# A change to a kernel

A Trainium2 kernel in raw Bass. Each change is traced through the code before it is run; then its result is given, and at the end why.

## The inputs

From the reference program:

~~~python
D_MODEL = 1024
BATCH = 1
SEQ = 512
DEPTH = 2
CHUNK = 64
N_A_LAYERS = DEPTH // 2
N_B_LAYERS = DEPTH - N_A_LAYERS
RET_HEADS = 8
RET_QK_DIM = D_MODEL // RET_HEADS
RET_V_DIM = 2 * RET_QK_DIM
RET_QK_WIDTH = RET_HEADS * RET_QK_DIM
RET_WIDTH = RET_HEADS * RET_V_DIM
RET_IN_WIDTH = 2 * RET_QK_WIDTH + 2 * RET_WIDTH
DIFF_HEADS = 8
DIFF_HEAD_DIM = D_MODEL // (2 * DIFF_HEADS)
DIFF_V_DIM = 2 * DIFF_HEAD_DIM
DIFF_QK_WIDTH = DIFF_HEADS * 2 * DIFF_HEAD_DIM
DIFF_WIDTH = DIFF_HEADS * DIFF_V_DIM
DIFF_IN_WIDTH = DIFF_QK_WIDTH + DIFF_WIDTH
KV_WIDTH = DIFF_QK_WIDTH + DIFF_WIDTH
ROPE_THETA = 10000.0
Q_BLOCK = 128
EPS = 1e-6
DEPTH_2 = 1
N_META = 16
D_FF = 2816
MLA_HEADS = 8
MLA_Q_RANK = 256
MLA_KV_RANK = 128
MLA_NOPE = 64
MLA_ROPE = 32
MLA_V = 64
GDN_HEADS = 8
GDN_DK = 64
GDN_DV = 64
CONV_K = 4
D_IN = sum(SPLITS)
GDN_CONV_CH = 2 * GDN_HEADS * GDN_DK + GDN_HEADS * GDN_DV
_drawn_inputs = setup_inputs
def setup_inputs(seed=0):
    out = dict(first_inputs(seed))
    for name, value in second_inputs(seed + 1).items():
        if name != "x":
            out[name + "_2"] = value
    return out
def setup_inputs(seed=0):
    import zlib
    import numpy as np
    out = dict(_drawn_inputs(seed))
    spreads = {}
    factors = {'kv_norm': 2.83,
     'lam_k1': 8.0,
     'lam_q2': 8.0,
     'sub_norm_b': 4.951,
     'ffn1_norm_2': 8.0,
     'mix_norm_2': 7.84,
     'q_norm_2': 8.0,
     'kv_norm_2': 23.967,
     'gdn_norm_2': 25.793,
     'ffn2_norm_2': 27.308,
     'final_norm_2': 8.171}
    for name, (base, spread) in spreads.items():
        noise = np.random.default_rng([zlib.crc32(name.encode()), seed]).standard_normal(out[name].shape)
        drawn = base * np.exp(spread * noise) if base else spread * noise
        out[name] = __import__('jax').numpy.asarray(drawn.astype(out[name].dtype))
    for name, factor in factors.items():
        out[name] = (out[name] * factor).astype(out[name].dtype)
    return out
~~~

## The kernel

This version passes the check below. Parts that the changes do not touch are left out, as marked.

~~~python
from contextlib import ExitStack
import numpy as np
import concourse.bass as bass
from concourse import mybir
F32 = mybir.dt.float32
F32R = mybir.dt.float32r
ALU = mybir.AluOpType
ACT = mybir.ActivationFunctionType
AX = mybir.AxisListType
P = 128
D = 1024
KC = D // P
SEQ = 512
META = 16
TOK = META + SEQ
HALF = TOK // 2
NT = SEQ // P
# ... lines 18 to 25 left out
MLA_NOPE, MLA_ROPE, MLA_V = 64, 32, 64
# ... lines 27 to 31 left out
UCOL = 256
UNIT = KC * UCOL
RAWS = 4
SPLITS = 3
# ... lines 36 to 60 left out
class Job:
    def __init__(self, units, at, fold=1, chunks=None, kc=KC, spread_after=None, ticks=None):
        self.units, self.fold, self.size, self.spread_after = units, fold, kc * UCOL, spread_after
        self.unit0, self.chunk0, self.tick0 = at
        self.end = (self.unit0 + units,
                    self.chunk0 + (2 * units // fold if chunks is None else chunks) + (spread_after is not None),
                    self.tick0 + (ticks or chunks or 2 * units))
def build(nc, A, out):
    ctx = ExitStack()
    with ctx:
# ... lines 71 to 76 stand in the diff
            at = ends[after] if over is None else starts[over]
            assert at + size <= LAST, (name, at + size - LAST)
            starts[name], ends[name] = at, at + size
            return nc.alloc_sbuf_tensor_at(name, list(shape), dt, offset=at)
        RES = place("residual", [P, KC, TOK], None)
        UH = place("u_hi", [P, KC, TOK], "residual", F32R)
        UL = place("u_lo", [P, KC, TOK], "u_hi", F32R)
        RAW = place("w_raw", [P, RAWS, UNIT], "u_lo")
        WH = place("w_hi", [P, SPLITS, UNIT], "w_raw", F32R)
        WL = place("w_lo", [P, RAWS, UNIT], None, F32R, over="w_raw")
# ... lines 87 to 90 left out
        SUMSQ = place("sumsq", [P, TOK], "ones")
        SQ = place("sq", [P, 2, TOK], "sumsq")
        TMP = place("tmp", [P, 2, TOK], "sq")
        SG = place("sg", [P, 2, TOK], "tmp")
        GAINS = place("gains", [P, P], "sg")
        GROW = place("gain_rows", [P, P], None, over="sumsq")
        STAT = place("stat", [P, 3, 8], "gains")
# ... lines 98 to 100 left out
        RSTD = place("rstd", [P, 8], "var_eps")
        MHALF = place("minus_half", [P, 8], "rstd")
# ... lines 103 to 116 left out
        X0 = place("x_rows", [P, NT, D], None, over="ret_v")
        M0 = place("meta_rows", [META, D], "x_rows")
# ... lines 119 to 133 left out
        RSUM = place("inv_sum", [P, 3, NT, 2], "exp_sum")
        COEF = place("coef", [P, 2], "inv_sum")
        SSQ = place("ssq", [P, NT], "coef")
# ... lines 137 to 212 left out
        PS = ctx.enter_context(nc.psum_tensor("ps", [P, 8, 512], F32))
        s_ident, s_ones, s_meta, s_gain0, s_gain, s_rope, s_w0, x_squared = [
# ... lines 215 to 217 left out
        rows_turned, rows_kept0, x_turned, x_kept = [
            sem(n) for n in ("rows_turned", "gains_kept", "x_turned", "x_kept")]
        raw_in = [sem(f"raw_in{i}") for i in range(RAWS)]
        hi_done, lo_done = sem("w_hi_done"), sem("w_lo_done")
        raw_half, hi_half, lo_half = sem("w_half_in"), sem("w_hi_half_done"), sem("w_lo_half_done")
# ... lines 223 to 230 left out
        t_done, uh_done, ul_done = sem("scaled_done"), sem("u_hi_done"), sem("u_lo_done")
# ... lines 232 to 295 left out
        j_ret_qk, j_ret_v, j_ret_gate = job(8), job(8), job(8, chunks=0)
# ... lines 297 to 315 left out
        for jb in (j_latent, j_delta):
# ... lines 317 to 368 left out
        SEQ_COLS, ALL_COLS, PLAIN = slice(META, TOK), slice(0, TOK), slice(0, SEQ)
# ... lines 370 to 386 left out
        def gain(name, k):
            return GAINS[:, gain_of[name] + k:gain_of[name] + k + 1]
# ... lines 389 to 455 left out
        FILL, FILL_BANKS, FILL_CHUNKS = 3 * KC, [6, 7], 2 * j_fill.units
# ... lines 457 to 542 left out
        def joined(ap, size, which):
            if len(ap.shape) == 2:
# ... lines 545 to 560 left out
        @block.sync
        def _(sp):
            sp.dma_start(IDENT[:, :], c_ident).then_inc(s_ident, 16)
            half = KC // 2 * UCOL
            for n, s in enumerate((raw_in[0], s_w0)):
                for t in range(2 * n, 2 * n + 2):
# ... lines 567 to 572 stand in the diff
                    if u == 0:
                        continue
                    if u >= RAWS:
                        sp.wait_ge(done, unit_ticks[u - RAWS])
                    if u == 1:
                        for a, landed in enumerate((raw_half, raw_in[u])):
                            sp.dma_start(RAW[:, u, a * UNIT // 2:(a + 1) * UNIT // 2].rearrange("p (c n) -> p c n", c=KC // 2),
                                         w_in_a[:, a * KC // 2:(a + 1) * KC // 2, UCOL:2 * UCOL]).then_inc(landed, 16)
                    else:
                        src(n // 4, n % 4, RAW[:, u % RAWS, :], raw_in[u % RAWS])
                    if u == 1:
# ... lines 584 to 589 stand in the diff
                                 w[:, :, bass.ds(4 * UCOL * i + (first + j * UCOL), UCOL)]).then_inc(s, 16)
                return f
            def folded(w, first, kc):
                def f(i, j, dst, s):
                    a = first + (j % 2) * kc
                    sp.dma_start(dst[:, 0:kc * UCOL].rearrange("p (c n) -> p c n", c=kc),
                                 w[:, a:a + kc, bass.ds(2 * UCOL * i + (j // 2) * UCOL, UCOL)]).then_inc(s, 16)
                return f
            load(j_ret_qk, cols(w_in_a, 0))
# ... lines 599 to 602 left out
            sp.wait_ge(yl_done, 2 * HEADS)
            sp.wait_ge(done, j_ret_out.end[2])
            sp.dma_start(DTAB[:, :, :], c_rope_diff).then_inc(s_rope, 16)
# ... lines 606 to 609 left out
            def pairs(w_gate, w_up, first):
                def f(i, j, dst, s):
                    w = (w_gate, w_up)[j % 2]
                    sp.dma_start(dst.rearrange("p (c n) -> p c n", c=KC),
                                 w[:, :, bass.ds(2 * UCOL * i + (first + (j // 2) * UCOL), UCOL)]).then_inc(s, 16)
                return f
            def down(w, first, kc):
                def f(i, j, dst, s):
                    sp.dma_start(dst[:, 0:kc * UCOL].rearrange("p (c n) -> p c n", c=kc),
# ... lines 619 to 628 left out
            def unit_dst(jb, n=0):
                u = jb.unit0 + n
                sp.wait_ge(done, unit_ticks[u - RAWS])
                return RAW[:, u % RAWS, :], raw_in[u % RAWS]
            gates_from = MLA_Q_RANK + MLA_KV_RANK + MLA_ROPE + 4 * GDN_WIDTH + 16
            def gate_unit(jb, n, gu):
                dst, s = unit_dst(jb, n)
                a = gates_from + gu % 2 * D + gu // 2 * UCOL
                sp.dma_start(dst.rearrange("p (c n) -> p c n", c=KC), w_in[:, :, a:a + UCOL]).then_inc(s, 16)
            def gate_kept(gate, semaphore, value):
                sp.wait_ge(semaphore, value)
                stage, _ = stage_of(gate)
                sp.dma_start(gate_store[gate], STAGE[stage][:, :]).then_inc(gate_stored[stage], 16)
# ... lines 642 to 646 left out
            for a, b, n in ((0, MLA_Q_RANK, MLA_KV_RANK + MLA_ROPE), (160, kr + 16, 16), (176, kr, 16),
                            (192, kr + MLA_ROPE + 3 * GDN_WIDTH, 64)):
                sp.dma_start(d3[:, :, a:a + n], w_in[:, :, b:b + n]).then_inc(s, 16)
            gate_unit(j_g1, 0, 1)
            dst, s = unit_dst(j_uq)
            for k in range(2):
                d3 = dst[:, 1024 * k:1024 * (k + 1)]
                for off, a, b, n in ((0, 0, 0, MLA_NOPE), (512, 0, MLA_NOPE, 32), (768, 0, MLA_NOPE + 16, 16),
                                     (768, 16, MLA_NOPE, 16)):
                    wide = MLA_NOPE if off == 0 else 32
                    sp.dma_start(d3[:, off:off + HEADS * wide].rearrange("p (h n) -> p h n", h=HEADS)[:, :, a:a + n],
                                 w_uq[:, k, :, b:b + n]).then_inc(s, 16)
            dst, s = unit_dst(j_ukv)
            for k in range(2):
                sp.dma_start(dst[:, 512 * k:512 * (k + 1)].rearrange("p (h n) -> p h n", h=HEADS),
                             w_ukv[:, :, MLA_NOPE * k:MLA_NOPE * (k + 1)]).then_inc(s, 16)
            sp.wait_ge(done, j_cq.tick0)
            sp.dma_start(MTAB[:, :, :], c_rope_mla).then_inc(s_rope, 16)
            sp.dma_start(CMASK[:, :], c_causal).then_inc(s_cmask, 16)
            sp.dma_start(ALROW[:, 0:8], A["a_log_2"]).then_inc(s_al, 16)
            sp.dma_start(ALROW[:, 8:16], A["dt_bias_2"]).then_inc(s_al, 16)
# ... lines 668 to 677 left out
            def gqkv_unit(n):
                dst, s = unit_dst(j_gqkv, n)
                sp.dma_start(dst.rearrange("p (c n) -> p c n", c=KC),
# ... lines 681 to 688 left out
            sp.wait_ge(kr_done, 4)
            sp.dma_start(TRI[:, :], c_tri).then_inc(s_tri, 16)
            first += 3 * GDN_WIDTH + 16
            def merge_unit(n):
                jb, w = ((j_latent, w_mla_o), (j_delta, w_gdn_o))[n // 2]
                dst, s = unit_dst(jb, n % 2)
                sp.dma_start(dst.rearrange("p (c n) -> p c n", c=4),
                             w[:, :, 2 * UCOL * (n % 2):2 * UCOL * (n % 2 + 1)]).then_inc(s, 16)
            for v in range(2):
                dst, s = unit_dst(j_fill, v)
                sp.dma_start(dst.rearrange("p (c n) -> p c n", c=KC),
# ... lines 700 to 709 left out
            for i, n in enumerate((2, 2, 5, 5)):
                sp.wait_ge(gate_stored[i], 16 * n)
            for q in range(2):
                for n in range(4):
                    if (q, n) == (1, 3):
                        for i in range(2):
                            sp.wait_ge(gate_stored[i], 16 * 3)
                    a = 4 * n + 2 * q
                    sp.dma_start(BACK[:, a:a + 2, :],
# ... lines 719 to 721 left out
            for t in range(NT):
                for a in range(2):
                    sp.wait_ge(row_half_done[a], t + 1)
                    sp.dma_start(out[0, P * t:P * (t + 1), 512 * a:512 * a + 512],
                                 OUTR[:, t, 512 * a:512 * a + 512]).then_inc(s_out, 16)
            sp.wait_ge(s_out, 32 * NT)
        @block.gpsimd
        def _(pool):
# ... lines 730 to 741 left out
            def lo_part(u, part, count):
                pool.wait_ge(hi_done, count)
                pool.tensor_tensor(WL[:, u % RAWS, part], RAW[:, u % RAWS, part], WH[:, u % SPLITS, part].bitcast(F32),
# ... lines 745 to 753 left out
            def root(name):
                n, cols = norms[name][:2]
                k, w = token_tiles(width_of(cols))
                pool.wait_ge(ms_done, n + 1)
                pool.tensor_tensor(STAT[0:w, 2, 0:k], STAT[0:w, 0, 0:k], MHALF[0:w, 0:k], ALU.pow).then_inc(root_done, 1)
            def residual_added(first):
                for k in range(1, KC):
                    pool.wait_ge(post_t, first + k + 1)
                    pool.tensor_tensor(RES[:, k, SEQ_COLS], RES[:, k, SEQ_COLS], TMP[:, k % 2, 0:SEQ],
# ... lines 763 to 773 stand in the diff
                lo(j_ret_gate.unit0 + h + 2)
                pool.wait_ge(ra_ve, h + 1)
                pool.tensor_tensor(RSTD[:, 0:NT], VEPS[:, 0:NT], MHALF[:, 0:NT], ALU.pow).then_inc(ra_rs, 1)
            split(j_ret_out)
            root("post0")
            residual_added(0)
            root("norm1")
# ... lines 781 to 792 left out
            root("post1")
            residual_added(KC)
            root("ffn1")
# ... lines 796 to 800 left out
            root("mix")
            for jb in (j_kvm, j_g1, j_uq):
                lo(jb.unit0)
            root("cq")
            lo(j_ukv.unit0)
            root("ckv")
# ... lines 807 to 867 left out
            root("ffn2")
# ... lines 869 to 871 left out
            root("final")
        @block.scalar
        def _(act):
            def hi_part(u, part, loaded):
                act.wait_ge(loaded, 16 * (u // RAWS + 1) + 16 * extra_loads(u))
                if u >= SPLITS:
                    act.wait_ge(done, unit_ticks[u - SPLITS])
                nc.scalar.activation(WH[:, u % SPLITS, part], RAW[:, u % RAWS, part], ACT.Copy).then_inc(hi_done, 1)
            def hi(u):
                if u < n_units:
                    hi_part(u, slice(0, size_of(u)), raw_in[u % RAWS])
            def next_hi(jb, i, j):
                u = jb.unit0 + 4 * i + j
                if u + 1 in seven_no and u not in seven_no:
                    return
                if u + 2 in seven_no:
                    first_rows_hi(u + 2)
                    last_rows_hi(u + 2)
                    summed_hi(u + 2)
                else:
                    hi(u + 2)
            def first_rows_hi(u):
                v = seven_no[u]
                a, b, half = u % RAWS, u % SPLITS, UNIT // 2
                act.wait_ge(done, unit_ticks[u - SPLITS])
                act.wait_ge(w_summed, 4 * v + 2)
                nc.scalar.activation(WH[:, b, 0:half], RAW[:, a, 0:half], ACT.Copy).then_inc(sum_hi, 1)
            def last_rows_hi(u):
                hi_part(u, slice(UNIT // 2, UNIT), raw_in[u % RAWS])
# ... lines 901 to 908 left out
            def square(src, q, width):
                if q >= 2:
                    act.wait_ge(sq_added, q - 1)
                nc.scalar.activation(halves(SQ[:, q % 2, 0:width]), src, ACT.Square).then_inc(sq_done, 1)
            def u_hi(name, k):
                cols = norms[name][1] if name != "norm1q" else SEQ_COLS
                nc.scalar.activation(UH[:, k, cols], RES[:, k, cols], ACT.Copy, scale=gain(name, k)).then_inc(uh_done, 1)
            def diagonal(name):
# ... lines 917 to 919 left out
                if n:
                    act.wait_ge(nb_done, n)
                for t in range(k):
                    last = nc.scalar.activation(DIAG[0:w, t * w:(t + 1) * w], IDENT[0:w, 0:w], ACT.Copy,
                                                scale=STAT[0:w, 2, t:t + 1])
                last.then_inc(diag_done, 1)
# ... lines 926 to 964 stand in the diff
                    wait(act, rope_done, 8 * i + max(2 * j + m - 1, 0))
                    nc.scalar.activation(SG[0:64, m, 0:SEQ], PS[64:128, 2 * slot, :], ACT.Copy).then_inc(shift_done, 1)
                    nc.scalar.activation(SG[64:128, m, 0:SEQ], PS[0:64, 2 * slot, :], ACT.Copy).then_inc(shift_done, 1)
            each(jb, body)
            jb = j_ret_v
            act.wait_ge(root_done, 1)
            def body(i, j):
                next_hi(jb, i, j)
                for m in range(2):
                    slot, uses = chunk_of(jb, i, j, m)
                    act.wait_ge(done, tick_of(jb, i, j, m))
                    for t in range(2):
                        last = nc.scalar.activation(V[:, NT * (4 * i + j) + 2 * m + t, :],
                                                    PS[:, 2 * slot, UCOL * t:UCOL * (t + 1)], ACT.Copy,
                                                    scale=STAT[:, 2, 2 * m + t:2 * m + t + 1])
# ... lines 980 to 984 left out
            for h in range(HEADS + 2):
# ... lines 986 to 988 left out
                if 1 <= h <= HEADS:
                    hi(j_ret_gate.unit0 + h + 1)
# ... lines 991 to 1004 left out
            def body(i, j):
                next_hi(jb, i, j)
                if j % 2:
                    for m in range(2):
# ... lines 1009 to 1012 left out
                        nc.scalar.activation(Y2[:, n, SEQ_COLS], acc(slot, SEQ), ACT.Copy,
                                             scale=gain("post0", n)).then_inc(ps_free[slot], 1)
            each(jb, body)
            def swap_quarters(jb, n0, scale):
                def body(i, j):
                    next_hi(jb, i, j)
                    for m in range(2):
# ... lines 1020 to 1022 left out
                        for a, b in ((0, 32), (32, 0), (64, 96), (96, 64)):
                            nc.scalar.activation(SG[a:a + 32, m, 0:SEQ], PS[b:b + 32, 2 * slot, :], ACT.Copy,
                                                 scale=scale).then_inc(shift_done, 1)
                each(jb, body)
            def keep_rows(jb, dst):
                def body(i, j):
                    next_hi(jb, i, j)
# ... lines 1030 to 1036 left out
                    for m in range(2):
                        slot, uses = chunk_of(jb, i, j, m)
                        act.wait_ge(done, tick_of(jb, i, j, m))
                        for t in range(2):
                            bank, c = row_half(jb, i, j, slot, t)
                            last = nc.scalar.activation(dst[:, 2 * m + t, UCOL * (4 * i + j):UCOL * (4 * i + j + 1)],
                                                        PS[:, bank, c:c + UCOL], ACT.Copy,
                                                        scale=STAT[:, 2, 2 * m + t:2 * m + t + 1])
# ... lines 1045 to 1057 left out
            for s in range(ITEMS + HEAD_LAG):
# ... lines 1059 to 1068 left out
                if s in (0, 9, 17, 25):
                    hi(j_diff_gate.unit0 + s // 8 + 2)
# ... lines 1071 to 1083 left out
                if s >= 7 and (s - 7) % NT == 0 and (s - 7) // NT < HEADS:
# ... lines 1085 to 1088 left out
                    for b in range(NT):
                        nc.scalar.activation(DSQ[:, b, :], PS[:, 6 + h % 2, P * b:P * (b + 1)], ACT.Square,
                                             scale=RSUM[:, h % 3, b, 0:1], accum_out=SSQ[:, b:b + 1]).then_inc(da_sq, 1)
                if s >= 5 and (s - 5) % NT == 0 and (s - 5) // NT < HEADS:
# ... lines 1093 to 1096 left out
                    nc.scalar.activation(GTANH[c % 2][:, :], GATE3[c % 3], ACT.Tanh, scale=0.5).then_inc(gate_tanh, 1)
# ... lines 1098 to 1102 left out
            def body(i, j):
                next_hi(jb, i, j)
                for m in range(2):
# ... lines 1106 to 1109 left out
                    nc.scalar.activation(Y2[:, n, SEQ_COLS], acc(slot, SEQ), ACT.Copy,
                                         scale=gain("post1", n)).then_inc(ps_free[slot], 1)
            each(jb, body)
            def ffn_act(name, number, after):
# ... lines 1114 to 1168 left out
                for part, (jg, jd) in enumerate(ffns[name]):
# ... lines 1170 to 1177 left out
                    def body(i, j):
                        if part == 0 and j < 2:
# ... lines 1180 to 1184 left out
                            nc.scalar.activation(UH[:, rows, cols], UN[:, rows, 0:width], ACT.Copy).then_inc(mix_hi, 1)
                        else:
                            next_hi(jd, i, j)
                        if part == len(FFN_PARTS) - 1:
                            for m in range(2):
# ... lines 1190 to 1192 left out
                                if after == "final":
                                    nc.scalar.activation(FN[:, k, :], RES[:, k, cols], ACT.Copy,
                                                         scale=gain(after, k)).then_inc(f_done, 1)
# ... lines 1196 to 1219 left out
            for name, dst, count in (("cq", CQH, 2), ("ckv", CKH, 1)):
                width = width_of(norms[name][1])
                diagonal(name)
                for k in range(count):
                    act.wait_ge(t_done, applied[name] - applied["cq"] + k + 1)
                    nc.scalar.activation(dst[:, k, :], TMP[:, k % 2, 0:width], ACT.Copy).then_inc(uh_done, 1)
                hi(j_ukv.unit0 if name == "cq" else j_gm.unit0)
            scale = float(MLA_NOPE + MLA_ROPE) ** -0.5
            for n in range(4):
# ... lines 1229 to 1232 left out
                nc.scalar.activation(QC[0:64, 2 * n + 1, :], PS[64:128, 2 * slot, :], ACT.Copy,
                                     scale=scale).then_inc(ps_free[slot], 1)
# ... lines 1235 to 1251 left out
            for s in range(HEADS * NT + MLA_LAG):
                if s < HEADS * NT:
# ... lines 1254 to 1259 left out
                    src = PS[:, k, 0:n] if n <= 512 else PS[:, k:k + 2, 0:HALF]
# ... lines 1261 to 1288 left out
            nc.scalar.activation(BETA[:, :, :], BA[:, :, 0:8], ACT.Exp, scale=-1.0).then_inc(g_act, 1)
# ... lines 1290 to 1322 left out
            for t in range(NT + 1):
# ... lines 1324 to 1340 left out
                while t < NT and next_unit < min(FILLED[t, "inv"] // 2 + 3, j_fill.units + 2):
                    hi(j_fill.unit0 + next_unit)
                    next_unit += 1
                if t == NT:
                    assert next_unit == j_fill.units + 2
                    hi(j_delta.unit0)
# ... lines 1347 to 1370 left out
            hi(j_delta.unit0 + 1)
# ... lines 1372 to 1378 left out
            hi(j_wout.unit0)
            for n in range(4):
# ... lines 1381 to 1383 left out
                if n == 1:
                    hi(j_wout.unit0 + 1)
            for j in range(j_wout.units):
                next_hi(j_wout, 0, j)
# ... lines 1388 to 1395 left out
            for t in range(NT):
                slot = row_slots[t]
                act.wait_ge(done, at_rows[2] + t + 1)
                nc.scalar.activation(OUTR[:, t, 0:512], PS[:, 2 * slot, :], ACT.Copy,
                                     scale=STAT[:, 2, t:t + 1]).then_inc(row_half_done[0], 1)
        @block.vector
        def _(dve):
# ... lines 1403 to 1411 left out
            def rstd(name):
                n, cols, _, _, features = norms[name]
                k, w = token_tiles(width_of(cols))
                sums = sums_at
                if name == "norm0":
                    dve.wait_ge(x_squared, NT)
                    sums = STAT[:, 0, :]
                else:
                    dve.wait_ge(ns_done, n)
                nc.vector.tensor_scalar(STAT[0:w, 0, 0:k], sums[0:w, 0:k], 1.0 / features, EPS, ALU.mult,
                                        ALU.add).then_inc(ms_done, 1)
# ... lines 1423 to 1436 left out
            def u_lo(name, k):
                cols = norms[name][1] if name != "norm1q" else SEQ_COLS
                dve.wait_ge(uh_done, applied[name] + k + 1)
                nc.vector.scalar_tensor_tensor(out=UL[:, k, cols], in0=RES[:, k, cols], scalar=gain(name, k),
                                               in1=UH[:, k, cols].bitcast(F32), op0=ALU.mult,
                                               op1=ALU.subtract).then_inc(ul_done, 1)
            def post(name, first, after):
                rstd(name)
                dve.wait_ge(nb_done, norms[name][0] + 1)
                for k in range(KC + 2):
                    if k < KC:
                        if k >= 2:
                            dve.wait_ge(res_done, first + k - 1)
                        nc.vector.tensor_tensor(TMP[:, k % 2, 0:SEQ], Y2[:, k, SEQ_COLS], spread_over(name),
                                                ALU.mult).then_inc(post_t, 1)
                    if k == 0:
                        dve.wait_ge(post_t, first + 1)
                        nc.vector.tensor_tensor(RES[:, 0, SEQ_COLS], RES[:, 0, SEQ_COLS], TMP[:, 0, 0:SEQ],
# ... lines 1455 to 1457 left out
                cols, q0 = norms[after][1], norms[after][3]
                for k in range(KC):
                    add_square(q0 + k, k == 0, width_of(cols))
                rstd(after)
                keep_rstd(after)
                dve.wait_ge(rb_done, {"norm1": 2, "ffn1": 3}[after])
# ... lines 1464 to 1472 stand in the diff
            nc.vector.tensor_copy(RES[:, :, 0:META], PS[:, 5, 0:KC * META].rearrange("p (k n) -> p k n", k=KC)).then_inc(rows_kept0, 1)
            dve.wait_ge(rows_kept0, 3)
            keep_rstd("norm0")
            dve.wait_ge(s_rope, 16)
            scale_rope(TAB, 1)
            jb = j_ret_qk
# ... lines 1479 to 1560 left out
            def rotate(jb, r0, tab, dst, scale):
                sh0 = 32 + 4 * (r0 - 16)
                def body(i, j):
                    for m in range(2):
# ... lines 1565 to 1570 left out
                        nc.vector.scalar_tensor_tensor(out=TMP[:, m, 0:SEQ], in0=acc(slot, SEQ), scalar=scale,
# ... lines 1572 to 1598 left out
            for s in range(ITEMS + HEAD_LAG):
# ... lines 1600 to 1624 left out
                if s in lo_steps:
                    u, q = lo_steps[s]
                    part = slice(q * UNIT // 4, (q + 1) * UNIT // 4)
# ... lines 1628 to 1678 left out
            def w_sums(u):
# ... lines 1680 to 1686 left out
                dve.wait_ge(raw_in[a], 16 * (u // RAWS + 1) + 16 * extra_loads(u))
# ... lines 1688 to 1860 left out
            for m in range(2):
                slot, _ = chunk_of(j_cq, 0, 0, m)
                dve.wait_ge(done, tick_of(j_cq, 0, 0, m))
                nc.vector.tensor_tensor(CQF[:, m, :], acc(slot, SEQ), RSTDB[:, SEQ_COLS], ALU.mult).then_inc(ps_free[slot], 1)
# ... lines 1865 to 1881 left out
            def normed(name, x, hi, lo, count, between):
# ... lines 1883 to 1899 left out
                for k in range(count):
                    dve.wait_ge(uh_done, a + k + 1)
# ... lines 1902 to 1909 left out
            scale = float(MLA_NOPE + MLA_ROPE) ** -0.5
# ... lines 1911 to 2018 left out
            def keep_fills(upto):
                for c in range(fills_kept[0], upto):
                    dve.wait_ge(done, fill_tick(c))
                    src = PS[:, FILL_BANKS[c % 2], :]
# ... lines 2023 to 2229 left out
            for k in range(KC):
                slot, uses = chunk_of(j_wout, 0, k // 2, k % 2)
                dve.wait_ge(done, tick_of(j_wout, 0, k // 2, k % 2))
                nc.vector.tensor_tensor(RES[:, k, SEQ_COLS], RES[:, k, SEQ_COLS], acc(slot, SEQ), ALU.add).then_inc(
# ... lines 2234 to 2239 left out
            rstd("ffn2")
# ... lines 2241 to 2243 left out
            rstd("final")
# ... lines 2245 to 2251 left out
        def _(pe):
            def mm(o, a, b, start=True, stop=True, **kw):
                return nc.tensor.matmul(o, a, b, start=start, stop=stop, **kw)
            def turn(o, x, n):
                return nc.tensor.transpose(o, x, IDENT[0:n, 0:n])
            def project(jb, xh, xl, cols, kc=KC, k_ready=None, after=None, last_k=None, units=None, second=None, between=None, at_chunk=None,
                        warm=None):
                width = width_of(cols)
                parts = [cols] if width <= 512 else [slice(0, HALF), slice(HALF, TOK)]
                def body(i, j):
                    n = 4 * i + j
                    u = jb.unit0 + n
                    f = j % jb.fold
                    slots = [chunk_of(jb, i, j, m) for m in range(2)]
# ... lines 2266 to 2272 stand in the diff
                    if n == 1 and second is not None:
                        second()
                    if n == 1 and after not in (None, "norm0", "norm1") and jb.spread_after is None:
                        norm_sums(after)
                    if n == 0 and last_k is not None:
                        order = [(m, k) for m in range(2) for k in range(kc - 1)] + [(m, kc - 1) for m in range(2)]
                    else:
                        order = [(m, k) for m in range(2) for k in range(kc)]
                    by_parts = n == 0 and k_ready is not None and k_ready[0] is ul_done
                    if by_parts:
                        for k in range(kc):
                            for high in (True, False):
                                for m in range(2):
# ... lines 2286 to 2290 left out
                                    if m == 0:
                                        pe.wait_ge(uh_done if high else ul_done, k_ready[1] + k + 1)
                                    wcols = slice(k * UCOL + m * P, k * UCOL + (m + 1) * P)
                                    for w, b, x in ((WH, u % SPLITS, xh), (WL, u % RAWS, xh)) if high else ((WH, u % SPLITS, xl),):
                                        for a, part in enumerate(parts):
                                            o = PS[:, 2 * slot + a, 0:part.stop - part.start]
                                            last = mm(o, w[:, b, wcols], x[:, k, part], start=high and k == 0 and w is WH,
# ... lines 2298 to 2301 left out
                    for m, k in order:
                        slot, uses = slots[m]
                        if between is not None and (m, k) == (1, 0):
                            between()
                        if after == "norm0" and (n, m, k) == (1, 1, 0):
# ... lines 2307 to 2311 left out
                        if f == 0 and k == 0:
                            slot_free(pe, slot, uses)
                            if at_chunk is not None:
                                at_chunk(2 * n + m, slot)
                        if n == 0 and last_k is not None and (m, k) == (0, kc - 1):
# ... lines 2317 to 2319 left out
                        if k_ready is not None and m == 0:
                            pe.wait_ge(k_ready[0], k_ready[1] + kx + 1)
                        first, final = kx == 0, f == jb.fold - 1 and k == kc - 1
                        for w, b, x, pss in ((WH, u % SPLITS, xh, 0), (WH, u % SPLITS, xl, 1), (WL, u % RAWS, xh, 2)):
# ... lines 2324 to 2329 left out
                        if n == 1 and m == 0 and after is not None:
                            if jb.spread_after is not None and k == kc - 2:
                                slot_free(pe, *spread_chunk(jb))
                                norm_sums(after)
                            if jb.spread_after is not None and k == kc - 1:
                                keep_clock(2 * spread_chunk(jb)[0], 9)
# ... lines 2336 to 2343 left out
            def project_rows(jb, xh, xl, col0):
                def body(i, j):
                    n = 4 * i + j
                    u = jb.unit0 + n
                    hi, lo = u % SPLITS, u % RAWS
                    pe.wait_ge(lo_done, u + 2)
                    by_chunk = jb is j_kv_v and n == jb.units - 1
# ... lines 2351 to 2357 left out
                    for m, t, k in order:
# ... lines 2359 to 2365 left out
                        mm(o, xh[:, k, c], WH[:, hi, w], start=k == 0, stop=False)
                        mm(o, xh[:, k, c], WL[:, lo, w], start=False, stop=False)
                        last = mm(o, xl[:, k, c], WH[:, hi, w], start=False, stop=k == KC - 1)
# ... lines 2369 to 2373 left out
            def gate_step(jb, c, k, banks, before):
# ... lines 2375 to 2382 left out
                mm(o, WH[:, u % SPLITS, w], UH[:, k, SEQ_COLS], start=k == 0, stop=False)
                mm(o, WH[:, u % SPLITS, w], UL[:, k, SEQ_COLS], start=False, stop=False)
                last = mm(o, WL[:, u % RAWS, w], UH[:, k, SEQ_COLS], start=False, stop=k == KC - 1)
                if k == KC - 1:
                    last.then_inc(done, 1)
            def keep_clock(bank, count):
                for _ in range(count):
                    mm(PS[:, bank, 0:P], ONES[:, :], IDENT[:, :])
            def norm_sums(name):
                n, cols, squares, before, _ = norms[name]
                k, w = token_tiles(width_of(cols))
                src = SUMSQ[:, :]
                if not squares:
                    pe.wait_ge(ckv_squared, 1)
                    src = SG[:, 1, :]
                else:
                    pe.wait_ge(sq_added, before + squares)
                for t in range(k):
                    last = mm(sums_at[0:w, t:t + 1], src[:, t * w:(t + 1) * w], ONES[:, 0:1])
# ... lines 2402 to 2413 left out
            def late_rows():
                pe.wait_ge(s_gain, 16 * (len(GAIN_ROWS) + len(other_rows(A))))
                turn(PS[:, 7, 0:N_ROWS], GROW[0:N_ROWS, :], N_ROWS).then_inc(rows_turned, 1)
                pe.wait_ge(s_meta, 16)
                for k in range(KC):
                    last = turn(PS[:, 5, k * META:(k + 1) * META], M0[:, k * P:(k + 1) * P], META)
                last.then_inc(rows_turned, 1)
            pe.wait_ge(s_ident, 16)
            pe.wait_ge(s_ones, 1)
            pe.wait_ge(s_gain0, 16)
            turn(PS[:, 0, 0:KC], GROW[0:KC, :], KC).then_inc(rows_turned, 1)
            for t in range(NT):
                pe.wait_ge(s_x[t], 16)
# ... lines 2427 to 2438 stand in the diff
                pe.wait_ge(ps_free[s], len([c for c in range(j_ret_v.end[1]) if c % SLOTS == s]))
            pe.wait_ge(rope_done, 2 * HEADS)
            def ret_turned(n):
                pe.wait_ge(ra_on, n // 2 + 1)
                if n:
                    pe.wait_ge(ra_e, n)
                for t in range(NT):
                    last = turn(PS[:, 7, P * t:P * (t + 1)], ON[n // 2 % 2][:, t, P * (n % 2):P * (n % 2 + 1)], P)
                last.then_inc(ra_t, 1)
            for h in range(HEADS + 1):
                if h < HEADS:
                    if h == 1:
                        keep_clock(7, 8)
# ... lines 2452 to 2482 left out
            keep_clock(idle_bank, 5)
            norm_sums("post0")
            keep_clock(idle_bank, 10)
            norm_spread("post0")
            keep_clock(idle_bank, 12)
            project(j_kv_k, UH, UL, SEQ_COLS, k_ready=(ul_done, applied["norm1"]), after="norm1", warm=(idle_bank, 15))
# ... lines 2489 to 2492 left out
            project_rows(j_kv_v, UH, UL, META)
            project(j_diff_q, UH, UL, SEQ_COLS, k_ready=(ul_done, applied["norm1q"]))
            pe.wait_ge(s_rows, 3)
            def head_turned(g):
                pe.wait_ge(da_wt, turn_no["head", g])
                pe.wait_ge(da_on, g + 1)
                for c in range(NT):
                    last = turn(PS[:, DIFF_TURN_BANK, P * c:P * (c + 1)], DON[:, g % 2, c, :], P)
                last.then_inc(da_t, 1)
            keep_clock(7, 18)
# ... lines 2503 to 2505 left out
            for s in range(ITEMS + NT):
# ... lines 2507 to 2521 left out
                if ("item", s - 2) in turn_no:
# ... lines 2523 to 2527 left out
                    for c in range(g % NT + 1):
                        last = turn(PS[:, DIFF_TURN_BANK, P * c:P * (c + 1)], DW[:, g % 2, P * c:P * (c + 1)], P)
# ... lines 2530 to 2545 left out
            def last_head():
                head_turned(HEADS - 1)
                keep_clock(7, 11)
            project(j_diff_out, DYH, DYL, PLAIN, k_ready=(yl_done, 16), last_k=last_head)
            idle_bank = next(b for b in (3, 5, 7) if b not in spread_banks["post1"])
            keep_clock(idle_bank, 5)
            norm_sums("post1")
            keep_clock(idle_bank, 10)
            norm_spread("post1")
            keep_clock(idle_bank, 12)
            def seven(name, number, jb, n, cols):
# ... lines 2557 to 2559 left out
                a, b, e = u % RAWS, u % SPLITS, v % 2
# ... lines 2561 to 2563 left out
                def own(row, col):
                    def at_k(k):
                        c = slice((k4 * row + k) * UCOL + P * col, (k4 * row + k) * UCOL + P * (col + 1))
                        return WH[:, b, c], WL[:, a, c]
# ... lines 2568 to 2573 left out
                def plain(k0, part):
                    return lambda k: (UH[:, k0 + k, part], UL[:, k0 + k, part])
# ... lines 2576 to 2581 left out
                for name in ORDER:
                    if name == "p1":
# ... lines 2584 to 2588 left out
                        if u in first_sevens or u - 1 in first_sevens:
                            for bank in (y, w):
                                mm(PS[:, bank, 0:half], WH[:, b, 0:P], UH[:, 0, low])
# ... lines 2592 to 3011 left out
GAIN_ROWS = [("pre_norm", 0), ("post_norm", 0), ("kv_norm", None), ("pre_norm", 1), ("post_norm", 1),
             ("ffn1_norm_2", 0), ("mix_norm_2", 0), ("ffn2_norm_2", 0), ("final_norm_2", None)]
SUB_ROW, GDN_ROW, QN_ROW, KVN_ROW, CONV_ROW = 72, 73, 74, 76, 77
N_ROWS = 125
def other_rows(A):
    return [(SUB_ROW, A["sub_norm_b"]), (GDN_ROW, A["gdn_norm_2"]),
            (QN_ROW, A["q_norm_2"].rearrange("a (c p) -> (a c) p", p=P)), (KVN_ROW, A["kv_norm_2"]),
            (CONV_ROW, A["conv_w_2"][0].rearrange("t (c p) -> (t c) p", p=P))]
def kernel(**inputs):
# ... lines 3021 to 3023 left out
    arrays, A = {}, {}
    for name in INPUTS:
        a = np.ascontiguousarray(inputs[name])
        arrays[f"in_{name}"] = a
        A[name] = nc.dram_tensor(f"in_{name}", a.shape, mybir.dt.from_np(a.dtype), kind="ExternalInput").ap()
# ... lines 3029 to 3032 left out
~~~

## The check

Each version is built for the chip and then run in the instruction-level simulator with its race detector on. The run must end, and the outputs must be finite and agree with the reference within bounds. A version can fail by a data race, a semaphore race, a deadlock, NaN or inf, wrong values, a read of memory that it has not written, or a refusal by the build. The simulator fills memory that was never written with NaN and refuses most reads of bytes that still belong to an earlier tile.

## Change 1, to the kernel above

~~~diff
--- before.py
+++ after.py
@@ -71,6 +71,7 @@
         def sem(name):
             return ctx.enter_context(nc.semaphore(name))
         FIRST, LAST = 16512, 229344
+        X_BANKS = [0, 2, 1, 3, 4, 5, 6, 7]
         ends, starts = {None: FIRST}, {}
         def place(name, shape, after, dt=F32, over=None):
             size = (int(np.prod(shape[1:])) * 4 + 31) // 32 * 32
@@ -567,6 +568,15 @@
                     sp.dma_start(X0[:, t, :], A["x"][0][P * t:P * (t + 1), :]).then_inc(s_x[t], 16)
                 sp.dma_start(RAW[:, 0, n * half:(n + 1) * half].rearrange("p (c n) -> p c n", c=KC // 2),
                              w_in_a[:, n * KC // 2:(n + 1) * KC // 2, 0:UCOL]).then_inc(s, 16)
+            def late_loads():
+                for g in range(1, len(GAIN_ROWS)):
+                    name, row = GAIN_ROWS[g]
+                    src = A[name] if row is None else A[name][row]
+                    sp.dma_start(GROW[g * KC:(g + 1) * KC, :], src.rearrange("(c p) -> c p", p=P)).then_inc(s_gain, 16)
+                for row, src in other_rows(A):
+                    sp.dma_start(GROW[row:row + src.shape[0], 0:src.shape[1]], src).then_inc(s_gain, 16)
+                sp.dma_start(GROW[GDN_ROW:GDN_ROW + 1, 64:128], A["gdn_norm_2"]).then_inc(s_gain, 16)
+                sp.dma_start(M0[:, :], A["meta_tokens_2"]).then_inc(s_meta, 16)
             def load(jb, src):
                 for n in range(jb.units):
                     u = jb.unit0 + n
@@ -584,6 +594,8 @@
                         sp.dma_start(TAB[:, :, :], c_rope_ret).then_inc(s_rope, 16)
                         for n, name in enumerate(("lam_q1", "lam_q2", "lam_k1", "lam_k2")):
                             sp.dma_start(LAMV[:, n, :], A[name]).then_inc(s_lamv, 16)
+                    if u == RAWS - 1:
+                        late_loads()
             def cols(w, first):
                 def f(i, j, dst, s):
                     sp.dma_start(dst.rearrange("p (c n) -> p c n", c=KC),
@@ -763,11 +775,11 @@
                                        ALU.add).then_inc(res_done, 1)
             lo_part(0, slice(0, UNIT // 2), 1)
             lo_part(0, slice(UNIT // 2, UNIT), 2)
-            root("norm0")
             pool.wait_ge(hi_half, 1)
             pool.tensor_tensor(WL[:, 1, 0:UNIT // 2], RAW[:, 1, 0:UNIT // 2], WH[:, 1, 0:UNIT // 2].bitcast(F32),
                                ALU.subtract).then_inc(lo_half, 1)
             lo_part(1, slice(UNIT // 2, UNIT), 3)
+            root("norm0")
             split(j_ret_qk)
             split(j_ret_v)
             for h in range(HEADS):
@@ -926,39 +938,39 @@
             def squares_after(name, k):
                 cols, q0 = norms[name][1], norms[name][3]
                 square(RES[:, k, cols], q0 + k, width_of(cols))
-            def gain_row(g):
-                name, row = GAIN_ROWS[g]
-                src = A[name] if row is None else A[name][row]
-                act.dma_start(GROW[g * KC:(g + 1) * KC, :], src.rearrange("(c p) -> c p", p=P)).then_inc(
-                    s_gain if g else s_gain0, 16)
-            gain_row(0)
-            for t in range(NT):
+            def row_squares(t):
                 act.wait_ge(s_x[t], 16)
                 if t:
                     act.wait_ge(x_squared, t)
                 nc.scalar.activation(XSQ[:, :], X0[:, t, :], ACT.Square, accum_out=STAT[:, 0, t:t + 1]).then_inc(x_squared, 1)
+            def first_u_hi(k):
+                act.wait_ge(x_turned, k + 1)
+                nc.scalar.activation(UH[:, k, SEQ_COLS], PS[:, X_BANKS[k], :], ACT.Copy, scale=gain("norm0", k)).then_inc(uh_done, 1)
+            act.dma_start(GROW[0:KC, :], A[GAIN_ROWS[0][0]][GAIN_ROWS[0][1]].rearrange("(c p) -> c p", p=P)).then_inc(s_gain0, 16)
+            row_squares(0)
+            row_squares(1)
+            hi_part(0, slice(0, UNIT // 2), raw_in[0])
+            row_squares(2)
             act.wait_ge(rows_kept0, 1)
-            for k in range(KC):
+            first_u_hi(0)
+            act.wait_ge(x_kept, 1)
+            first_u_hi(1)
+            hi_part(0, slice(UNIT // 2, UNIT), s_w0)
+            for k in range(2, KC):
                 act.wait_ge(x_turned, k + 1)
-                nc.scalar.activation(RES[:, k, SEQ_COLS], PS[:, k, :], ACT.Copy).then_inc(x_kept, 1)
-                nc.scalar.activation(UH[:, k, SEQ_COLS], PS[:, k, :], ACT.Copy, scale=gain("norm0", k)).then_inc(uh_done, 1)
-                if k == 0:
-                    hi_part(0, slice(0, UNIT // 2), raw_in[0])
-                if k == 3:
-                    hi_part(0, slice(UNIT // 2, UNIT), s_w0)
+                nc.scalar.activation(RES[:, k, SEQ_COLS], PS[:, X_BANKS[k], :], ACT.Copy)
+                first_u_hi(k)
+                if k == 4:
+                    act.wait_ge(raw_half, 16)
+                    nc.scalar.activation(WH[:, 1, 0:UNIT // 2], RAW[:, 1, 0:UNIT // 2], ACT.Copy).then_inc(hi_half, 1)
+            hi_part(1, slice(UNIT // 2, UNIT), raw_in[1])
+            row_squares(3)
+            hi(j_ret_qk.unit0 + 2)
             diagonal("norm0")
-            for g in range(1, len(GAIN_ROWS)):
-                gain_row(g)
-            for row, src in other_rows(A):
-                act.dma_start(GROW[row:row + src.shape[0], 0:src.shape[1]], src).then_inc(s_gain, 16)
-            act.dma_start(GROW[GDN_ROW:GDN_ROW + 1, 64:128], A["gdn_norm_2"]).then_inc(s_gain, 16)
-            act.dma_start(M0[:, :], A["meta_tokens_2"]).then_inc(s_meta, 16)
-            act.wait_ge(raw_half, 16)
-            nc.scalar.activation(WH[:, 1, 0:UNIT // 2], RAW[:, 1, 0:UNIT // 2], ACT.Copy).then_inc(hi_half, 1)
-            hi_part(1, slice(UNIT // 2, UNIT), raw_in[1])
             jb = j_ret_qk
             def body(i, j):
-                next_hi(jb, i, j)
+                if (i, j) != (0, 0):
+                    next_hi(jb, i, j)
                 for m in range(2):
                     slot, uses = chunk_of(jb, i, j, m)
                     act.wait_ge(done, tick_of(jb, i, j, m))
@@ -1464,9 +1476,14 @@
             dve.wait_ge(rows_turned, 1)
             nc.vector.tensor_copy(GAINS[:, 0:KC], PS[:, 0, 0:KC]).then_inc(rows_kept0, 1)
             dve.wait_ge(rows_kept0, 1)
-            rstd("norm0")
+            dve.wait_ge(x_turned, 2)
+            nc.vector.tensor_copy(RES[:, 1, SEQ_COLS], PS[:, X_BANKS[1], :]).then_inc(x_kept, 1)
+            dve.wait_ge(uh_done, 1)
+            nc.vector.tensor_copy(RES[:, 0, SEQ_COLS], PS[:, X_BANKS[0], :]).then_inc(x_kept, 1)
+            dve.wait_ge(x_kept, 2)
             for k in range(KC):
                 u_lo("norm0", k)
+            rstd("norm0")
             dve.wait_ge(rows_turned, 2)
             nc.vector.tensor_copy(GAINS[:, KC:N_ROWS], PS[:, 7, KC:N_ROWS]).then_inc(rows_kept0, 1)
             dve.wait_ge(rows_turned, 3)
@@ -2266,7 +2283,6 @@
                     if warm is not None and n == 2:
                         keep_clock(*warm)
                     if u == 1:
-                        keep_clock(3, 11)
                         pe.wait_ge(lo_half, 1)
                     elif u:
                         pe.wait_ge(lo_done, u + 2)
@@ -2427,12 +2443,11 @@
                 for k in list(range(1, KC)) + [0] if t == 0 else range(KC):
                     if t == 0 and k == 0:
                         pe.wait_ge(rows_kept0, 1)
-                    last = turn(PS[:, k, t * P:(t + 1) * P], X0[:, t, k * P:(k + 1) * P], P)
+                    last = turn(PS[:, X_BANKS[k], t * P:(t + 1) * P], X0[:, t, k * P:(k + 1) * P], P)
                     if t == NT - 1:
                         last.then_inc(x_turned, 1)
-            pe.wait_ge(uh_done, 1)
-            keep_clock(0, 9)
-            pe.wait_ge(uh_done, 3)
+            pe.wait_ge(uh_done, 2)
+            pe.wait_ge(x_kept, 2)
             project(j_ret_qk, UH, UL, SEQ_COLS, k_ready=(ul_done, 0), after="norm0")
             project_rows(j_ret_v, UH, UL, META)
             for s in range(SLOTS):
~~~

### Trace

1. Hunks in order.
- `X_BANKS = [0, 2, 1, 3, 4, 5, 6, 7]`: a list, no memory.
- SP: `late_loads()` takes GROW rows 8 and up and M0 from the ACT queue (s_gain, s_meta), called at `u == RAWS - 1`.
- Pool: `root("norm0")` moves behind the lo parts of units 0 and 1.
- ACT: squares, UH copies, hi splits reordered; RES 0 and 1 leave ACT; `hi(j_ret_qk.unit0 + 2)` hoisted, skipped at (0, 0).
- DVE: copies RES 1 and RES 0 out of PSUM, incrementing x_kept; `rstd("norm0")` after the u_lo loop.
- PE: `keep_clock(3, 11)` and `keep_clock(0, 9)` removed; turns go to `X_BANKS[k]`; waits become uh_done 2 and x_kept 2.

2. SP loads. j_ret_qk has 8 units and unit 0 is skipped. Units 1, 2, 3 meet no `wait_ge(done, ...)`, because that needs `u >= RAWS` with RAWS = 4. After unit 3, `late_loads` issues without a wait, so it cannot hang behind PE. s_gain: g = 1..8 gives 8, other_rows gives 5, the second GDN half gives 1, so 14 * 16 = 224. PE waits `16 * (len(GAIN_ROWS) + len(other_rows(A)))` = 16 * (9 + 5) = 224. That is the full total, so no partial count can pass it. GROW rows 0..7 still come from ACT on s_gain0, so rows 0..124 are all written before the turn.

3. Can the earlier GROW load hit live bytes? GROW lies over sumsq (512 of its 2112 bytes). PE's first turn reads GROW[0:8], while the late loads write partitions 8 and up. Norm0 sums come from STAT, not SUMSQ. The two GDN_ROW loads take columns 0:64 and 64:128, disjoint. M0 lies directly behind X0 inside ret_v; V is written only in the j_ret_v loop, after PE's late rows. Where XSQ lies is left out; nothing printed puts it on M0 or GROW.

4. hi_done numbering. ACT increments in this order: unit 0 first half 1, unit 0 second half 2, unit 1 second half 3, `hi(2)` 4. Unit 1's first half uses hi_half. Pool waits 1, 2, hi_half 1, 3, the same order. lo_done becomes 1, 2, 3, then unit 2 gives 4, which meets PE's `u + 2`. `hi(2)` needs raw_in[2], issued without a wait, and 2 < SPLITS, so no done wait. The guard at (0, 0) keeps it from running twice; at (0, 1) `next_hi` goes on with unit 3, whose wait on unit 0's tick remains.

5. PSUM banks 0 and 2, the riskiest new sharing. x chunk 0 is in bank 0 and chunk 1 in bank 2.
- GAINS: DVE reads bank 0; PE at t = 0 writes k = 1..7 first (banks 2, 1, 3..7) and waits rows_kept0 1 before bank 0.
- ACT reads bank 0 for UH 0 after x_turned 1. DVE reads bank 2 for RES 1 after x_turned 2. Different banks.
- DVE then `wait_ge(uh_done, 1)` before bank 0, so ACT's read of bank 0 has completed.
- ACT `wait_ge(x_kept, 1)` before bank 2. Can the wrong increment meet this? x_kept is now raised only by DVE, RES 1 first; so value 1 means bank 2 was released.
- ACT on bank 2 and DVE on bank 0 may then overlap, on different banks.
The PSUM page of the Trainium skill makes two engines on one bank and quadrant a collision, even reads; these two waits exclude it.

6. Remaining chunks, k = 2..7. ACT alone reads chunk k from bank X_BANKS[k] (1, 3, 4, 5, 6, 7), after x_turned k + 1. PE at t = 3 walks k in order, so when k's turn has completed PE is writing only later banks. Nothing on DVE reads these chunks from those banks.

7. PE's first projection. The printed output is `PS[:, 2 * slot + a, ...]`; the slot order from chunk_of is left out, but the new layout indicates unit 0 uses banks 0 and 2. uh_done 2 releases ACT's reads of both, x_kept 2 releases DVE's. Unit 0 waits per k on uh_done and ul_done up to 8, so before unit 1 begins every bank has been read, including 5 and 7 that `late_rows` rewrites. If unit 0's slots were other banks, the two waits would not suffice; that mapping is not printed.

8. u_lo reads RES. k = 0 and 1: DVE wrote them, then waits its own x_kept 2, so the same-engine read-after-write has the semaphore the VectorE page asks for. k = 2..7: the RES copy on ACT lost its increment; the following UH copy raises uh_done k + 1. Is the RES write covered? ScalarE is strict FIFO by the TensorE page, and the increment rides on the later ACT instruction's completion, so the earlier write is behind it. u_lo's own wait is uh_done k + 1. Closed.

9. x_kept used to reach 8 and now ends at 2. Any wait for a larger value would hang. The printed lines hold no other waiter; some PE and DVE lines are left out.

10. Cycles. ACT's `first_u_hi(1)` needs DVE's RES 1, which needs PE's turns and rows_kept0. DVE's RES 0 needs ACT's UH 0, earlier in ACT's queue. DVE's rstd needs x_squared 4, i.e. `row_squares(3)`, which sits behind unit 1's hi part on ACT and waits only on s_x[3] and x_squared 3. Pool's root needs ms_done 1; its preceding lo parts need hi_done 3, earlier on ACT. `diagonal("norm0")` comes after all of these. PE's unit 1 needs lo_half and lo_done 3, both ahead of root on Pool. Unit 2's lo is behind root, and root never depends on PE past the turns. No cycle.

11. `row_squares(3)` now runs while u_lo writes UL. X0 is not overwritten by then, and STAT[:, 0, 3] is read only after x_squared 4. XSQ's place is left out, so an overlap with UL cannot be excluded, nor is one shown.

12. The removed keep_clock calls wrote junk to banks 3 and 0 and incremented nothing. The new DVE copies are fp32 from PSUM to SBUF, legal, one tensor input.

13. Weighing. Every printed dependency closes. The riskiest new access is DVE and ACT sharing banks 0 and 2; `act.wait_ge(x_kept, 1)` and `dve.wait_ge(uh_done, 1)` close it, and PE's waits on uh_done 2 and x_kept 2 close the reuse. The residual risk is in unseen x_kept waiters and XSQ's address. The forecast is a pass.

Verdict before the run: it passes the check (chance of passing: 82 in 100).

### Result

The version passed the check. It also gave the right result on a Trainium2 chip.

## Why change 1 passed

A near version failed with a data race:

~~~text
PsumBankConflict: PSUM bank conflict (core 0): Activation READ(ps) and the earlier DVE READ(ps) both use PSUM bank 0, partitions 0-31, and nothing orders them: the earlier instruction is DVE instruction #2 and engine Activation is only synchronized with DVE instructions through #1.
Prior Instruction I-3693 : DVE TensorCopy wait:S[x_turned]>=1 out=[dt.float32@residual_49_set+16:[[4224, 128], [1, 512]]] in=[dt.float32@ps_set:[[4096, 128], [1, 512]]]  update:S[x_kept]++1
[cut]
~~~

From that version to this one:

~~~diff
--- before.py
+++ after.py
@@ -954,4 +954,5 @@
             act.wait_ge(rows_kept0, 1)
             first_u_hi(0)
+            act.wait_ge(x_kept, 1)
             first_u_hi(1)
             hi_part(0, slice(UNIT // 2, UNIT), s_w0)
@@ -1476,7 +1477,8 @@
             nc.vector.tensor_copy(GAINS[:, 0:KC], PS[:, 0, 0:KC]).then_inc(rows_kept0, 1)
             dve.wait_ge(rows_kept0, 1)
-            for k in range(2):
-                dve.wait_ge(x_turned, k + 1)
-                nc.vector.tensor_copy(RES[:, k, SEQ_COLS], PS[:, X_BANKS[k], :]).then_inc(x_kept, 1)
+            dve.wait_ge(x_turned, 2)
+            nc.vector.tensor_copy(RES[:, 1, SEQ_COLS], PS[:, X_BANKS[1], :]).then_inc(x_kept, 1)
+            dve.wait_ge(uh_done, 1)
+            nc.vector.tensor_copy(RES[:, 0, SEQ_COLS], PS[:, X_BANKS[0], :]).then_inc(x_kept, 1)
             dve.wait_ge(x_kept, 2)
             for k in range(KC):
@@ -2445,7 +2447,4 @@
                     if t == NT - 1:
                         last.then_inc(x_turned, 1)
-            pe.wait_ge(uh_done, 1)
-            pe.wait_ge(x_kept, 1)
-            keep_clock(0, 4)
             pe.wait_ge(uh_done, 2)
             pe.wait_ge(x_kept, 2)
~~~

The riskiest place is bank 0 (x chunk 0, `X_BANKS[0]`) and bank 2 (chunk 1), each read by both ACT, for UH, and DVE, for RES. Two engines reading one PSUM bank and quadrant at once is a `PSUM_COLLISION` by the PSUM skill page, reads against reads included.

Three lines keep the readers apart. DVE copies bank 2 first, while ACT may be on bank 0. `dve.wait_ge(uh_done, 1)` then holds DVE off bank 0 until ACT's first UH copy has completed. `act.wait_ge(x_kept, 1)` holds ACT off bank 2 until RES 1 is copied.

The near version copied RES 0 first, after `x_turned` 1 alone. Its message names that DVE copy (I-3693, bank 0, `wait:S[x_turned]>=1`) and an Activation read of bank 0. ACT was synchronized with DVE only through instruction #1, likely the GAINS copy that raises `rows_kept0`; the copy is #2. The ACT instruction is not named; it is likely `first_u_hi(0)`. Bank 2 had the same unordered pair by the code, but the message does not report it.

PE reuses the banks only after `uh_done` 2 and `x_kept` 2. The chip gave the right result for this version; the near version on the chip: not run.

The trace in hindsight. The forecast was right. Step 5 decided it: it pairs each read of banks 0 and 2 with the wait that separates it, and the pair on bank 0 is the one in the near version's message.

Step 10 puts `diagonal("norm0")` after Pool's root, which fits the code: it scales by `STAT[0:w, 2, t:t + 1]`, which root writes, though the lines where it would wait for root are left out.

Steps 7, 9 and 11 leaned on left-out lines: the slot order, other `x_kept` waiters, XSQ's place. The pass settles them for the simulator.

To carry over. When a change moves one of two copies out of a PSUM bank to another engine, check that a semaphore orders the two reads of each bank, since reads by two engines on one bank and quadrant collide.
